# A change to a kernel

A Trainium2 kernel in raw Bass. Each change is traced through the code before it is run; then its result is given, and at the end why.

## The inputs

From the reference program:

~~~python
D_MODEL = 1024
BATCH = 1
SEQ = 256
DEPTH = 1
D_PLE = 256
RWKV_WIDTH = D_MODEL // 2
RWKV_HEAD = 64
RWKV_HEADS = RWKV_WIDTH // RWKV_HEAD
DECAY_LORA = 64
AAA_LORA = 64
GATE_LORA = 128
GN_EPS = RWKV_HEAD * 1e-5
DIFF_WIDTH = D_MODEL // 2
DIFF_HEADS = 4
DIFF_HEAD_DIM = DIFF_WIDTH // DIFF_HEADS // 2
SUBLN_EPS = 1e-5
Q_BLOCK = 128
D_FF = 4 * D_MODEL
NORM_EPS = 1e-6
RWKV_COLS = 3 * RWKV_WIDTH + DECAY_LORA + AAA_LORA + GATE_LORA
ATTN_COLS = 3 * DIFF_WIDTH
GATE_COLS = 2 * D_MODEL
IN_COLS = RWKV_COLS + ATTN_COLS + GATE_COLS
DEPTH_2 = 2
HEAD_DIM = 64
N_HEADS = D_MODEL // HEAD_DIM
D_MIX = N_HEADS * HEAD_DIM
H_A = N_HEADS // 2
H_B = N_HEADS - H_A
H_C = N_HEADS // 2
H_D = N_HEADS - H_C
D_FF_2 = 256 * ((8 * D_MODEL + 3 * 256 - 1) // (3 * 256))
FFN_RES_WEIGHT = 0.5
MOBA_BLOCK = 256
MOBA_TOPK = 3
MOBA_Q_BLOCK = 64
DILATED_BRANCHES = ((128, 1), (512, 4), (2048, 16))
ROPE_THETA = 10000.0
RMS_EPS = 1e-6
N_EVEN = (DEPTH_2 + 1) // 2
def setup_inputs(seed=0):
    out = dict(first_inputs(seed))
    for name, value in second_inputs(seed + 1).items():
        if name != "x":
            out[name + "_2"] = value
    return out
def setup_inputs(seed=0):
    import zlib
    import numpy as np
    out = dict(_drawn_inputs(seed))
    spreads = {}
    factors = {'rwkv_w2': 8.0,
     'rwkv_a0': 3.825,
     'rwkv_a2': 4.428,
     'rwkv_k_k': 7.146,
     'rwkv_k_a': 3.362,
     'rwkv_lnx_w': 3.559,
     'rwkv_lnx_b': 8.0,
     'lam_k1': 2.771,
     'lam_k2': 4.343,
     'norm_ple_g': 8.0,
     'norm_ffn1_2': 4.858,
     'norm_mix_2': 3.583,
     'g_q_b_2': 8.0,
     'g_k_b_2': 8.0,
     'b_f_2': 3.969,
     'g_q_c_2': 8.0,
     'g_k_c_2': 22.07,
     'g_q_d_2': 24.315,
     'g_k_d_2': 23.197,
     'norm_ffn2_2': 5.701}
    for name, (base, spread) in spreads.items():
        noise = np.random.default_rng([zlib.crc32(name.encode()), seed]).standard_normal(out[name].shape)
        drawn = base * np.exp(spread * noise) if base else spread * noise
        out[name] = jnp.asarray(drawn.astype(out[name].dtype))
    for name, factor in factors.items():
        out[name] = (out[name] * factor).astype(out[name].dtype)
    return out
~~~

## The kernel

This version passes the check below. Parts that the changes do not touch are left out, as marked.

~~~python
import math
from contextlib import ExitStack
import numpy as np
import concourse.bass as bass
from concourse import mybir
F = mybir.dt.float32
R = mybir.dt.float32r
ALU = mybir.AluOpType
ACT = mybir.ActivationFunctionType
AX = mybir.AxisListType
S = 256
D = 1024
# ... lines 13 to 36 left out
        per = PIECE // w
# ... lines 38 to 77 left out
    at, n = {}, 0
    for name, w in COLS:
        at[name] = n
# ... lines 81 to 87 left out
    at, n = {}, 0
    for name, w in CONSTS:
        at[name] = (n, w)
# ... lines 91 to 93 left out
    at, n = const_at()
# ... lines 95 to 101 left out
    same = t // 16 == n // 16
# ... lines 103 to 134 left out
    at, n = {}, 0
    for name, w in SMALL:
        at[name] = (n, w)
# ... lines 138 to 141 left out
        self.sem = sem
# ... lines 143 to 149 left out
        self.at = {}
# ... lines 151 to 162 left out
def program(nc, ws, xin, pin, colsin, constin, smallin, rowin, out):
# ... lines 164 to 167 left out
    with ExitStack() as ctx:
# ... lines 169 to 186 left out
        full = [sem(f"bank_full{i}") for i in range(8)]
        free = [sem(f"bank_free{i}") for i in range(8)]
# ... lines 189 to 201 left out
        rwkv_v = Named(sem("rwkv_dve"))
# ... lines 203 to 250 left out
        class Arena:
            def __init__(self, start=0):
                self.p = arena0 + start
            def __call__(self, shape, dt=F):
                size = 4 * int(np.prod(shape[1:]))
                names[0] += 1
                t = at(f"a{names[0]}", shape, dt, self.p)
                self.p += (size + 31) // 32 * 32
                assert self.p <= arena_end, (self.p - arena0, arena_end - arena0)
                return t
            def here(self):
                return self.p - arena0
        banks = [ctx.enter_context(nc.psum_tensor(f"ps{i}", [128, 512], F)) for i in range(8)]
        def K(name, rows=128):
# ... lines 265 to 275 left out
        ident = K("ident")
# ... lines 277 to 282 left out
        def b4(sl):
            return banks[sl.b][:, :].rearrange("p (u n) -> p u n", u=4)
        def b8(sl):
            return banks[sl.b][:, :].rearrange("p (u n) -> p u n", u=8)
        def first4(sl):
            return banks[sl.b][:, 0:256].rearrange("p (u n) -> p u n", u=4)
# ... lines 289 to 292 left out
        ar = Arena()
# ... lines 294 to 297 left out
        AR = ar([128, 4, 2, 2, 128])
        BT = ar([128, 4, 2, 128])
        KT = ar([128, 4, 2, 128])
# ... lines 301 to 319 left out
        YT = BT[:, :, :, :].rearrange("p c b n -> p c (b n)")
        BK0 = Arena(8 * 4 * S)([128, 2, 512])
        BKN = [[BK0[:, 0, :], BK0[:, 1, :]], [nt[0][:, :], nt[1][:, :]]]
        sw_ar, cum_ar, EP_ar, aa_ar, kk_ar, sq_ar = [Arena(keep + n * 16 * S) for n in range(6)]
        SS = [None] + [cum_ar([128, 4, 64]) for _ in range(3)]
        ub_ar = Arena(14 * 4 * S)
        far_ar = Arena(vend + 3 * 16 * S)
        def two(ar_):
# ... lines 328 to 333 stand in the diff
        oaL = Arena(vend + 4 * 16 * S)([128, 4, S], R)
        dar = Arena(vend)
        qT = dar([128, 4, S])
        kTt = dar([128, 4, S])
        vN = dar([128, 2, 512])
        obH = Arena(vend)([128, 4, S], R)
        obL = Arena(vend + 16 * S)([128, 4, S], R)
        gB = Arena(0)([128, 8, S])
# ... lines 342 to 349 left out
        gar = Arena(16 * 1024)
# ... lines 351 to 353 left out
        fa = Arena(0)
# ... lines 355 to 362 left out
        sgt = Arena(0)([128, 2, D])
        ga_ = Arena(0)
# ... lines 365 to 372 left out
        ta = Arena(0)
        amH = ta([128, 8, S], R)
        amL = ta([128, 8, S], R)
        Q = ta([128, 8, S])
        KK = ta([128, 8, S])
# ... lines 378 to 382 left out
        fg_rep = Arena(ta.here())([8, 128])
# ... lines 384 to 409 left out
        def emit(kind, **fields):
            for eng in [k for k in fields if k in due]:
                cur[0] = max(cur[0], due[eng]) + fields.pop(eng)
                due[eng] = cur[0]
                cur[0] += HANDOVER
            fields["kind"] = kind
            script.append(fields)
            return fields
        def take(scratch=False):
            b = idle_banks.pop(0)
            uses[b] += 1
            fills[b] += not scratch
            cur[0] = max(cur[0], bank_due[b])
            return Slot(b, uses[b], fills[b])
        def give(sl):
            idle_banks.append(sl.b)
            bank_due[sl.b] = cur[0]
# ... lines 427 to 429 left out
        def room(n):
            while len(idle_banks) < n:
                yield None
# ... lines 433 to 485 left out
        def cols_step(i, j, u, k, nk, src, slot, needs, wide=False):
# ... lines 487 to 531 left out
        def wide_piece(name, layer, c, needs, begin, evac):
# ... lines 533 to 535 left out
            sls = []
# ... lines 537 to 550 left out
        def wide_runs(name, layer, c, needs, begin, evac):
# ... lines 552 to 555 left out
            sls = [take(), take()]
# ... lines 557 to 566 left out
        runs = [0]
        def wide_two(jobs, needs):
            i0 = next_piece[0]
            sls = {}
# ... lines 571 to 598 left out
        def rows_mat(name, layer, kts, c, width, src, needs, evac, holds=False):
# ... lines 600 to 628 left out
        def rows_into_x(name, layer, kts, src, needs, evac, nm, have=None, turn=0):
# ... lines 630 to 722 left out
        class Norm:
# ... lines 724 to 784 left out
            def rows(self):
# ... lines 786 to 937 left out
        state = {}
# ... lines 939 to 972 left out
        def rwkv_keys():
# ... lines 974 to 984 left out
            for u, sl in enumerate(sums):
# ... lines 986 to 988 left out
            while "table" not in state:
# ... lines 990 to 1002 left out
            while "decays" not in state:
                yield None
            yield "dve"
            rwkv_v.mark("beta", "ab")
            emit("alpha_beta", dve=3.7)
            state["ab"] = cur[0]
# ... lines 1009 to 1013 left out
            rwkv_v.mark("rho", "fade", "rk")
            emit("rho", dve=2.7)
            yield from have(7)
            for q in range(2):
                yield "pe"
                yield from room(1)
                sl = take()
# ... lines 1021 to 1025 left out
            for u in range(2):
                yield "pe"
                yield from room(1)
                sl = take()
# ... lines 1030 to 1033 left out
            state["bonus"] = sl
            for blk in range(2):
                for n in range(2):
                    yield "pe"
                    yield from room(1)
                    sl = take()
                    emit("bk_turn", pe=0.37, n=n, blk=blk, slot=sl, bonus=state["bonus"])
                    yield "act"
# ... lines 1042 to 1047 stand in the diff
            if blk == 1:
                yield from have(7)
            at_ = {}
            def score(l, r, v, outs, over=None):
                yield "pe", state["ab"]
                yield from room(2)
                sls = [take(), take()]
                emit("score", pe=0.62, slots=sls, blk=blk, l=l, r=r, v=rwkv_v.at[v])
                yield "dve"
                emit("score_out", dve=0.65 * len(outs), slots=sls, blk=blk, outs=outs, over=over)
                for sl in sls:
                    give(sl)
                for dst, _ in outs:
                    at_[dst] = sls[1]
            def prods(*jobs, meet=None):
                sls = []
                at = 0.0
                if meet:
                    state["parts", meet, blk] = [part(l, r) for _, l, r, _, _ in jobs]
                for n, (dst, l, r, plus, over) in enumerate(jobs):
                    if meet and blk == 1:
                        while ("met", meet, n) not in state:
                            yield None
                        sl, at = state["met", meet, n]
                    elif meet:
                        while ("parts", meet, 1) not in state:
                            yield None
                        yield "pe"
                        yield from room(2)
                        sl, other = take(), take()
                        emit("prod", pe=1.09, slot=sl, parts=[(sl, *part(l, r)), (other, *state["parts", meet, 1][n])])
                        state["met", meet, n] = other, cur[0]
                    else:
                        yield "pe"
                        yield from room(1)
                        sl = take()
                        emit("prod", pe=1.09, slot=sl, parts=[(sl, *part(l, r))])
                    sls.append(sl)
                done = {}
                for sl, (dst, l, r, plus, over) in zip(sls, jobs):
                    if plus is None:
                        yield "act", at
                        emit("prod_out", act=0.52, slot=sl, blk=blk, dst=dst, over=done.get(over))
                    else:
                        yield "dve", at
                        emit("prod_add", dve=0.6, slot=sl, blk=blk, dst=dst, plus=plus, at_plus=at_.get(plus))
                    give(sl)
                    done[dst] = sl
                at_.update(done)
            def part(l, r):
                return blk, l, r, at_[l], at_[r]
            def with_eye(dst, src, over):
                yield "dve"
                emit("with_eye", dve=0.62, blk=blk, dst=dst, src=src, at=at_[src], over=at_[over], last=at_.get("eye", 0),
                     v=eye_v.add())
                at_["eye"] = eye_v.n
                at_[dst] = Slot(None, eye_v.n, None)
            yield from score("be", "al", "ab", [(0, "dgt")])
            yield from score("al", "be", "ab", [(1, "dgn"), (2, "ofn")])
            yield from with_eye(5, 0, 0)
            yield from prods((3, 0, 1, None, None), (4, 1, 0, None, None))
            if blk == 0:
                yield from prods((0, 3, 5, 5, None), (1, 4, 3, None, None), (5, 3, 4, None, 0), meet="U4")
                yield from prods((4, 1, 0, 0, None), (3, 5, 1, None, None), meet="U8")
            else:
                yield from with_eye(0, 3, 4)
                yield from prods((0, 0, 5, None, None), (1, 4, 3, None, None), (5, 3, 4, None, 0), meet="U4")
                yield from with_eye(4, 1, 5)
                yield from prods((4, 4, 0, None, None), (3, 5, 1, None, None), meet="U8")
            yield from prods((0, 3, 4, 4, None))
            yield from prods((1, 0, 2, None, None), (3, 2, 0, None, None), meet="M")
# ... lines 1119 to 1125 stand in the diff
            yield from room(1)
            sl = take()
            emit("own", pe=1.08, slot=sl, blk=blk, at=at_[2], vn=state["vn"])
# ... lines 1129 to 1135 stand in the diff
        def rwkv_chain():
            old = None
            for blk in range(2):
                while ("mats", blk) not in state:
                    yield None
                at_ = state["mats", blk]
                for q in range(2):
                    w = state["own", blk]
                    if old:
# ... lines 1145 to 1166 stand in the diff
                        yield from room(1)
                        sl = take()
                        emit("state", pe=1.13, slot=sl, blk=blk, q=q, u=w, bk=state["bk", blk])
                        yield "dve"
                        emit("state_out", dve=0.45 + 0.45 * (old is not None), slot=sl, n=2 * blk + q + 1)
                        give(sl)
                        state["s", 2 * blk + q + 1] = old = sl
                state["solved", blk] = w
        def rwkv_out(blk):
            while ("solved", blk) not in state:
                yield None
            at_ = state["mats", blk]
            yield "pe"
            yield from room(1)
            old = take()
            emit("y_old", pe=0.55 + 0.55 * blk, slot=old, blk=blk, s=state["s", 2 * blk + 1])
            yield "act"
            emit("y_old_out", act=0.5, slot=old, blk=blk)
            give(old)
            yield "pe"
            yield from room(2)
            sls = [take(), take()]
            emit("y", pe=1.14, slots=sls, blk=blk, u=[state["u", blk, q] for q in range(2)], rb=at_[3], rk=at_[4])
            yield "dve"
            emit("y_out", dve=0.73, slots=sls, blk=blk, old=old)
            for sl in sls:
# ... lines 1193 to 1195 left out
            emit("gn_sq", act=0.6, blk=blk, y=sls[1])
            yield "pe"
            yield from room(3)
            a, b, g = take(), take(), take()
# ... lines 1200 to 1299 left out
        def shifts():
            for n in range(len(RWKV_ORDER)):
                while len(to_shift) <= n:
# ... lines 1303 to 1311 left out
        def mixers_fill(nm):
            for p, c in enumerate(RWKV_ORDER):
                def shift(sl, c, nxt, p=p):
                    early.append((p, c, sl, cur[0]))
                    if p == 1:
                        nm.rows()
# ... lines 1318 to 1340 left out
                emit("ga", dve=0.7, slot=sl, n=(c - 3328) // 128)
                state["gA", (c - 3328) // 512] = sl
                if nxt:
                    emit_lo(nxt)
            for c in range(3328, 4352, 256):
                yield from cols_piece("w_in", 0, c, "h", nm.h_needs, ga)
            def gb(sl, c, nxt):
                emit("gb", dve=0.7, slot=sl, n=(c - 4352) // 128)
# ... lines 1349 to 1354 stand in the diff
            while "ob" not in state or "gates" not in state:
                yield None
            def pb(sl, c, nxt):
                emit("pb", dve=0.7, slot=sl, n=c // 128, sig=state["sig", "B", c // 512])
                if nxt:
                    emit_lo(nxt)
            for c in range(0, 1024, 512):
                if c:
                    yield "pe"
                    while "oa" not in state:
# ... lines 1365 to 1411 left out
        def swiglu(n, layer, nm, nxt_nm):
            at_ = {}
# ... lines 1414 to 1439 left out
            straight(rows_into_x(f"ffn{n}_w_down_2", layer, 22, "a", lambda k, b: (ff_v.sem, at_[k]), x_add(by_half),
# ... lines 1441 to 1659 left out
        def tensor_program(e):
            def claim(sl):
                if sl.n > 1:
                    e.wait_ge(free[sl.b], sl.n - 1)
            def read_out(sl):
                e.wait_ge(free[sl.b], sl.n)
            def half(n):
                return slice(64 * n, 64 * n + 64)
# ... lines 1668 to 1677 left out
            for s in script:
# ... lines 1679 to 1837 left out
                elif kind == "v_turn":
                    claim(sl)
                    e.wait_ge(c_ready.sem, 7)
                    for c in range(4):
                        t = e.transpose(banks[sl.b][:, 128 * c:128 * c + 128], vT[:, c, 128 * s["q"]:128 * s["q"] + 128], ident)
                    t.then_inc(full[sl.b], 1)
                elif kind == "bonus":
                    u = s["u"]
                    claim(sl)
                    e.wait_ge(rwkv_v.sem, rwkv_v.at["rk"])
# ... lines 1848 to 1851 left out
                elif kind == "bk_turn":
                    claim(sl)
                    read_out(s["bonus"])
                    e.wait_ge(rwkv_v.sem, rwkv_v.at["kap"])
                    src = (BT, KT)[s["n"]]
                    for c in range(4):
                        t = e.transpose(banks[sl.b][:, 128 * c:128 * c + 128], src[:, c, s["blk"], :], ident)
                    t.then_inc(full[sl.b], 1)
                elif kind == "score":
                    for z in s["slots"]:
                        claim(z)
                    e.wait_ge(rwkv_v.sem, s["v"])
                    side = {"al": AR[:, :, s["blk"], 0, :], "rh": AR[:, :, s["blk"], 1, :], "be": BT[:, :, s["blk"], :],
                            "ka": KT[:, :, s["blk"], :]}
                    l, r = side[s["l"]], side[s["r"]]
                    for i in range(4):
                        for g, q in ((0, 0), (1, 1), (0, 1), (1, 0)):
                            z = s["slots"][g]
                            t = e.matmul(banks[z.b][half(q), 64 * i:64 * i + 64], l[half(g), i, half(q)],
                                         r[half(g), i, half(q)], start=True, stop=True)
                            if i == 3 and (g, q) in ((0, 1), (1, 0)):
                                t.then_inc(full[z.b], 1)
                elif kind == "prod":
                    for z, _, _, _, at_l, at_r in s["parts"]:
                        claim(z)
# ... lines 1877 to 1881 left out
                    for h in range(8):
                        for n, (z, blk, l, r, _, _) in enumerate(s["parts"]):
                            for q in range(2):
                                t = e.matmul(banks[z.b][half(q ^ n), 64 * h:64 * h + 64], TB[blk][l][half(q), h, :],
                                             TB[blk][r][half(q), h, :], start=True, stop=True)
                            if h == 7:
                                t.then_inc(full[z.b], 1)
                elif kind == "own":
                    claim(sl)
                    read_out(s["at"])
                    read_out(s["vn"])
                    for h in range(8):
                        for q in range(2):
                            t = e.matmul(banks[sl.b][half(q), 64 * h:64 * h + 64], TB[s["blk"]][2][half(q), h, :],
                                         VN[half(q), s["blk"], head(h)], start=True, stop=True)
                    t.then_inc(full[sl.b], 1)
                elif kind == "from_state":
# ... lines 1899 to 1904 stand in the diff
                                         AR[half(g), i, s["blk"], 0, half(s["q"])], SS[s["n"]][half(g), i, :],
# ... lines 1906 to 1920 stand in the diff
                    read_out(s["u"])
                    blk, rows = s["blk"], half(s["q"])
                    for i in range(4):
                        for g in range(2):
                            h = 4 * g + i
                            o = banks[sl.b][half(g), 64 * i:64 * i + 64]
                            e.matmul(o, BKN[blk][1][rows, head(h)], VN[rows, blk, head(h)], start=True, stop=False)
                            t = e.matmul(o, BKN[blk][0][rows, head(h)], TB[blk][1][rows, h, :], start=False, stop=True)
                    t.then_inc(full[sl.b], 1)
                elif kind == "y_old":
                    blk = s["blk"]
                    claim(sl)
                    read_out(s["s"])
                    for q in range(1 - blk, 2):
                        for i in range(4):
                            for g in range(2):
                                c = slice(128 * i + 64 * q, 128 * i + 64 * q + 64)
                                t = e.matmul(banks[sl.b][half(g), c], SS[2 * blk + q][half(g), i, :],
                                             AR[half(g), i, blk, 1, half(q)], start=True, stop=True)
                    t.then_inc(full[sl.b], 1)
                elif kind == "y":
                    blk = s["blk"]
                    for z in s["slots"]:
                        claim(z)
                    for x in s["u"] + [s["rb"], s["rk"]]:
                        read_out(x)
                    for i in range(4):
                        for g in range(2):
                            h = 4 * g + i
                            for q, z in enumerate(s["slots"]):
                                e.matmul(banks[z.b][half(g), 64 * i:64 * i + 64], VN[half(q), blk, head(h)],
                                         TB[blk][4][half(q), h, :], start=True, stop=False)
                            for q, z in enumerate(s["slots"]):
                                t = e.matmul(banks[z.b][half(g), 64 * i:64 * i + 64], TB[blk][1][half(q), h, :],
                                             TB[blk][3][half(q), h, :], start=False, stop=True)
                                if h == 7:
                                    t.then_inc(full[z.b], 1)
                elif kind == "gn_sum":
                    blk, a, b, g = s["blk"], s["a"], s["b"], s["g"]
                    tok = slice(128 * blk, 128 * blk + 128)
                    for x in (a, b, g):
                        claim(x)
# ... lines 1963 to 1969 left out
                elif kind == "d_soft":
                    h = s["h"]
                    for z in s["slots"]:
                        claim(z)
# ... lines 1974 to 2020 left out
                elif kind == "sb_z":
# ... lines 2022 to 2026 left out
                    for c0, k0, q0, q1 in ((0, 0, 0, 256), (256, 128, 128, 256)):
                        for p, z in enumerate(s["slots"]):
                            rows = slice(64 * p, 64 * p + 64)
                            t = e.matmul(banks[z.b][:, c0:c0 + q1 - q0], KK[rows, m, k0:k0 + 128], Q[rows, m, q0:q1],
# ... lines 2031 to 2033 left out
                elif kind == "sb_sum":
                    e.wait_ge(head_v.sem, s["v"])
                    for p, c in enumerate(s["slots"]):
                        claim(c)
                        o = banks[c.b]
                        parts = EH[s["m"] % 2][:, p, :], EL[s["i"]][:, p, :]
                        for n, E in enumerate(parts):
                            e.matmul(o[:, 0:256], ntri, E[:, 0:256], start=n == 0, stop=False)
                        for n, E in enumerate(parts):
                            e.matmul(o[:, 128:256], nones, E[:, 256:384], start=False, stop=n == 1)
                        for n, E in enumerate(parts):
                            t = e.matmul(o[:, 256:384], ntri, E[:, 256:384], start=n == 0, stop=n == 1)
                        t.then_inc(full[c.b], 1)
                elif kind == "soft":
                    m = s["m"]
                    for z in s["slots"]:
                        claim(z)
                    e.wait_ge(s["q_at"][0], s["q_at"][1])
                    e.wait_ge(s["k_at"][0], s["k_at"][1])
                    if s["fg"]:
                        e.wait_ge(fg_v.sem, s["fg"])
                        for p, z in enumerate(s["slots"]):
                            h, rows = 2 * m + p, slice(64 * p, 64 * p + 64)
                            e.matmul(banks[z.b][:, 0:384], bc(selr[rows, h:h + 1], 1, 128), fgb[rows, :], start=True,
                                     stop=False)
                    for q, (a0, a1) in enumerate(((0, 128), (128, 384))):
                        for p, z in enumerate(s["slots"]):
                            rows = slice(64 * p, 64 * p + 64)
                            t = e.matmul(banks[z.b][:, a0:a1], Q[rows, m, 128 * q:128 * q + 128], KK[rows, m, 0:a1 - a0],
# ... lines 2063 to 2065 left out
                elif kind == "soft_turn":
                    e.wait_ge(head_v.sem, s["w"])
                    for p, c in enumerate(s["slots"]):
                        claim(c)
                        for i in range(3):
                            t = e.transpose(banks[c.b][:, 128 * i:128 * i + 128], Eb[s["i"]][:, p, 128 * i:128 * i + 128],
                                            ident)
                        t.then_inc(full[c.b], 1)
                elif kind == "pv":
                    m = s["m"]
                    claim(sl)
                    e.wait_ge(s["et"][0], s["et"][1])
                    e.wait_ge(s["vv"][0], s["vv"][1])
                    for b, c0, q0 in ((0, 0, 0), (1, 256, 128)):
                        for p in range(2):
                            h = 2 * m + p
                            t = e.matmul(banks[sl.b][64 * p:64 * p + 64, q0:256], VV[:, b, 64 * h:64 * h + 64],
                                         ETb[s["i"]][:, p, c0:c0 + 256 - q0], start=b == 0, stop=b == 1)
# ... lines 2084 to 2089 stand in the diff
                e.wait_ge(free[sl.b], sl.n)
            def after_own():
                own[0] += 1
                e.wait_ge(act_own, own[0])
            e.dma_start(const[:, 0:256], constin[:, 0:256]).then_inc(ident_in, 16)
            e.dma_start(cols[:, :], colsin).then_inc(first_in, 16)
            for s in script:
                kind = s["kind"]
                sl = s.get("slot")
                if kind == "hi":
# ... lines 2100 to 2103 left out
                    n = slice(0 if j else PIECE // 2, PIECE)
                    e.copy(hi[j % NSPL][:, n], raw[j % NRAW][:, n]).then_inc(hi_ready, 1)
                elif kind == "first_hi":
                    n = slice(0, PIECE // 2)
                    e.wait_ge(first_raw, 16)
                    e.copy(hi[0][:, n], raw[0][:, n]).then_inc(first_hi, 1)
                elif kind == "n_part":
                    b, h = s["b"], s["h"]
                    read_out(sl)
                    e.copy(HH[:, 4 * h:4 * h + 4, 128 * b:128 * b + 128], n4[s["n"] % 2]).then_inc(h_hi.sem, 1)
# ... lines 2114 to 2130 left out
                elif kind == "f_stat":
                    b, h = s["b"], s["h"]
                    o = slice(512 * h, 512 * h + 512)
# ... lines 2134 to 2147 left out
                elif kind == "lora_out":
# ... lines 2149 to 2151 left out
                    for u in range(2):
                        o = slice(256 * u, 256 * u + 256)
# ... lines 2154 to 2189 left out
                elif kind == "v_out":
                    ready(sl)
                    e.copy(VN[:, s["q"], :], banks[sl.b][:, :]).then_inc(free[sl.b], 1)
                elif kind == "bk_out":
                    ready(sl)
                    e.copy(BKN[s["blk"]][s["n"]], banks[sl.b][:, :]).then_inc(free[sl.b], 1)
                elif kind == "prod_out":
                    if s["over"]:
                        read_out(s["over"])
                    ready(sl)
                    e.copy(TB[s["blk"]][s["dst"]][:, :, :], b8(sl)).then_inc(free[sl.b], 1)
# ... lines 2201 to 2210 stand in the diff
                    e.copy(YT[:, :, 128 * s["blk"] + first:128 * s["blk"] + 128],
                           b4(sl)[:, :, first:128]).then_inc(free[sl.b], 1)
                elif kind == "gn_sq":
                    blk = s["blk"]
                    read_out(s["y"])
                    e.activation(m2[blk], YT[:, :, 128 * blk:128 * blk + 128], ACT.Square).then_inc(rwkv_a.sem, 1)
                elif kind == "gn_mean":
                    blk = s["blk"]
                    ready(s["b"])
                    e.activation(m1[blk], b4(s["a"]), ACT.Copy, scale=1.0 / 64)
                    e.activation(m2[blk], b4(s["a"]), ACT.Square, scale=1.0 / 64).then_inc(free[s["a"].b], 1)
# ... lines 2222 to 2234 left out
                elif kind == "oa_hi":
                    read_out(s["gated"])
                    e.copy(oaH[:, :, 128 * s["blk"]:128 * s["blk"] + 128], m1[s["blk"]]).then_inc(rwkv_a.sem, 1)
# ... lines 2238 to 2246 left out
                elif kind == "d_turned":
                    ready(sl)
                    e.copy(ETs[:, :], banks[sl.b][:, 0:384]).then_inc(free[sl.b], 1)
# ... lines 2250 to 2258 left out
                elif kind == "d_hi":
                    e.wait_ge(diff_v.sem, s["v"])
                    e.copy(obH[:, s["h"], :], oT[:, :]).then_inc(diff_a.sem, 1)
# ... lines 2262 to 2271 left out
                elif kind == "pa":
                    n = s["n"]
                    e.wait_ge(merge_v.sem, s["v"])
                    e.copy(mH[:, n:n + 2, :], gA[:, n:n + 2, :]).then_inc(merge_a.sem, 1)
                elif kind == "half":
# ... lines 2277 to 2279 left out
                    e.copy(half_to[s["to"]][s["j"]][:, s["u"], :], b2(sl)[:, 1, :]).then_inc(half_a.sem, 1)
                elif kind == "relu":
                    n = s["n"]
                    e.wait_ge(ff_v.sem, s["v_r"])
                    e.copy(sH[:, n:n + 2, :], rl[(n // 2) % 2][:, :, :]).then_inc(ff_a.sem, 1)
                elif kind == "p_split":
                    e.wait_ge(p_in, 16)
                    e.copy(pH[:, :, :], pr[:, :, :]).then_inc(ple_a.sem, 1)
                elif kind == "ple":
                    ready(sl)
                    e.copy(plo[:, s["b"], 512 * s["h"]:512 * s["h"] + 512], banks[sl.b][:, :]).then_inc(free[sl.b], 1)
# ... lines 2291 to 2298 left out
                elif kind == "up":
                    m = s["m"]
                    e.wait_ge(ff_v.sem, s["v_u"])
                    e.copy(aH[:, m:m + 2, :], sgm[s["j"]][:, :, :]).then_inc(ff_a.sem, 1)
# ... lines 2303 to 2316 left out
                elif kind == "qn_out":
                    dst = (Q if s["qk"] == "Q" else KK)[:, s["n0"]:s["n0"] + 4, 128 * s["b"]:128 * s["b"] + 128]
                    ready(sl)
                    e.activation(dst, b4(sl), ACT.Copy, scale=s["scale"]).then_inc(free[sl.b], 1)
# ... lines 2321 to 2325 left out
                elif kind == "fg_w":
                    e.copy(selr[:, 0:8], K("sel"))
                    e.copy(wfh[:, :], SM("wf")).then_inc(fg_a.sem, 1)
# ... lines 2329 to 2336 left out
                elif kind == "sb_log":
                    E, ET = Eb[s["i"]], ETb[s["i"]]
                    for p, z in enumerate(s["slots"]):
                        ready(z)
                        e.copy(ET[:, p, :], banks[z.b][:, 0:384]).then_inc(free[z.b], 1)
# ... lines 2342 to 2348 left out
                elif kind == "sb_hi":
# ... lines 2350 to 2356 left out
                    e.copy(EH[s["m"] % 2][:, :, :], Eb[s["i"]][:, :, :]).then_inc(head_a.sem, 1)
# ... lines 2358 to 2370 left out
                elif kind == "turn_out":
                    for p, c in enumerate(s["slots"]):
                        ready(c)
                        e.copy(ETb[s["i"]][:, p, :], banks[c.b][:, 0:384]).then_inc(free[c.b], 1)
                elif kind == "o_hi":
                    ready(sl)
                    e.copy(amH[:, s["m"], :], banks[sl.b][:, 0:256]).then_inc(head_a.sem, 1)
        def vector_program(e):
            own = [0]
            def ready(sl):
                e.wait_ge(full[sl.b], sl.f)
            def read_out(sl):
                e.wait_ge(free[sl.b], sl.n)
            def after_own():
                own[0] += 1
                e.wait_ge(dve_own, own[0])
# ... lines 2387 to 2399 left out
            def add_halves(s, to):
                kind, j = s["kind"], s.get("j", s.get("n", 0) // 2 % 2)
                for u, x in enumerate((s["other"], s["slot"])):
                    e.wait_ge(half_a.sem, s["halves"][u])
                    e.tensor_tensor(to[:, u, :], b2(x)[:, 0, :], half_to[kind][j][:, u, :], ALU.add).then_inc(free[x.b], 1)
# ... lines 2405 to 2413 left out
            for s in script:
# ... lines 2415 to 2422 left out
                elif kind == "n_part":
# ... lines 2424 to 2430 left out
                    e.tensor_tensor(n4[n % 2], b4(sl), bc(g, 2, 128), ALU.mult).then_inc(free[sl.b], 1)
# ... lines 2432 to 2437 left out
                elif kind == "n_diag":
# ... lines 2439 to 2441 left out
                    e.tensor_scalar(dg[:, 1, :], ident, rstd[1], None, ALU.mult).then_inc(diag_ready.sem, 1)
# ... lines 2443 to 2453 left out
                    e.wait_ge(fin_a.sem, s["row"])
# ... lines 2455 to 2467 left out
                    e.wait_ge(factors.sem, s["at"])
# ... lines 2469 to 2512 left out
                elif kind == "alpha_beta":
                    e.wait_ge(rwkv_v.sem, rwkv_v.at["kk"])
                    e.wait_ge(rwkv_a.sem, rwkv_a.at["in"])
                    e.tensor_tensor(AR[:, :, :, 0, :], kk2, sw2, ALU.mult).then_inc(dve_own, 1)
# ... lines 2517 to 2528 left out
                elif kind == "rho":
                    e.wait_ge(c_ready.sem, 5)
                    e.wait_ge(rwkv_a.sem, max(rwkv_a.at["ep"], rwkv_a.at["emid"]))
                    e.tensor_tensor(AR[:, :, :, 1, :], r2, EP[:, :, :, :], ALU.mult).then_inc(rwkv_v.sem, 1)
# ... lines 2533 to 2545 left out
                elif kind == "score_out":
                    if s["over"]:
                        read_out(s["over"])
                    e.wait_ge(rwkv_v.sem, rwkv_v.at["ab"])
# ... lines 2550 to 2554 left out
                            t = e.tensor_tensor(TB[s["blk"]][dst][:, 4 * g:4 * g + 4, :], first4(z), bm(mask), ALU.mult)
                        t.then_inc(free[z.b], 1)
                    read_out(s["slots"][0])
                elif kind == "with_eye":
                    T = TB[s["blk"]]
# ... lines 2560 to 2563 left out
                    e.tensor_tensor(T[s["dst"]][:, :, :], T[s["src"]][:, :, :], bm("eye", 8),
                                    ALU.add).then_inc(eye_v.sem, 1)
                elif kind == "prod_add":
                    T = TB[s["blk"]]
# ... lines 2568 to 2576 left out
                    e.tensor_tensor(T[s["dst"]][:, :, :], b8(sl), plus, ALU.add).then_inc(free[sl.b], 1)
                elif kind == "from_out":
                    rows = slice(64 * s["q"], 64 * s["q"] + 64)
                    read_out(s["own"])
                    for g, z in enumerate(s["slots"]):
                        w = TB[s["blk"]][1][rows, 4 * g:4 * g + 4, :]
                        ready(z)
                        e.tensor_tensor(w, first4(z)[rows, :, :], w, ALU.add).then_inc(free[z.b], 1)
                    read_out(s["slots"][0])
                elif kind == "y_out":
                    blk = s["blk"]
                    read_out(s["old"])
                    for q, z in enumerate(s["slots"]):
# ... lines 2590 to 2592 left out
                        if 2 * blk + q == 0:
                            e.tensor_copy(y, first4(z)).then_inc(free[z.b], 1)
                        else:
                            e.tensor_tensor(y, first4(z), y, ALU.add).then_inc(free[z.b], 1)
# ... lines 2597 to 2622 left out
                elif kind == "gn_gate":
# ... lines 2624 to 2628 left out
                    e.tensor_tensor(m1[blk], m1[blk], b4(sl), ALU.mult).then_inc(free[sl.b], 1)
# ... lines 2630 to 2765 left out
                elif kind == "qk_a":
                    dst = (Q if s["qk"] == "Q" else KK)[:, s["n"]:s["n"] + 2, :]
                    ready(sl)
                    e.scalar_tensor_tensor(dst, b2(sl), s["scale"], RB2, ALU.mult, ALU.mult).then_inc(free[sl.b], 1)
# ... lines 2770 to 2817 left out
                elif kind == "fg_sum":
# ... lines 2819 to 2826 left out
                    e.tensor_copy(fg_rep[:, :].rearrange("p (o n) -> p o n", o=4),
                                  bc(K("ident", 8)[:, 0:32].rearrange("p (o n) -> p o n", o=1), 1, 4)).then_inc(fg_v.sem, 1)
                elif kind == "fg_out":
# ... lines 2830 to 2833 left out
                    for p in (32, 96):
                        rows = slice(p, p + 32)
                        low = fgb[rows, 128:384]
                        e.tensor_tensor(low, banks[sl.b][rows, 0:256], low.bitcast(F), ALU.subtract).then_inc(
# ... lines 2838 to 2884 left out
        def gpsimd_program(e):
            own = [0]
            def after_own(t):
                t.then_inc(pool_own, 1)
                own[0] += 1
                e.wait_ge(pool_own, own[0])
# ... lines 2891 to 2918 left out
                    e.wait_ge(fin_v.sem, s["sums"])
# ... lines 2920 to 2926 left out
        def sync_program(e):
# ... lines 2928 to 2939 left out
            for s in script:
# ... lines 2941 to 2965 left out
                elif kind == "store":
                    for n, (from_, v) in enumerate(s["x"]):
                        o = slice(512 * (n % 2), 512 * (n % 2) + 512)
                        e.wait_ge(from_, v)
# ... lines 2970 to 3005 left out
    for n, src in (("gq", "g_q_b_2"), ("gk", "g_k_b_2"), ("gqd", "g_q_d_2"), ("gkd", "g_k_d_2")):
# ... lines 3007 to 3032 left out
~~~

## The check

Each version is built for the chip and then run in the instruction-level simulator with its race detector on. The run must end, and the outputs must be finite and agree with the reference within bounds. A version can fail by a data race, a semaphore race, a deadlock, NaN or inf, wrong values, a read of memory that it has not written, or a refusal by the build. The simulator fills memory that was never written with NaN and refuses most reads of bytes that still belong to an earlier tile.

## Change 1, to the kernel above

~~~diff
--- before.py
+++ after.py
@@ -328,6 +328,9 @@
             return [ar_([128, 8, 64]) for _ in range(2)]
         TB = [two(far_ar) + two(far_ar) + two(aa_ar), two(ub_ar) + two(sw_ar) + two(kk_ar)]
         assert ub_ar.here() <= low
+        alpha_ar = Arena(0)
+        for blk in range(2):
+            TB[blk].append(alpha_ar([128, 8, 64]))
         m1 = [TB[blk][4][:, :, :].rearrange("p (c m) n -> p c (m n)", m=2) for blk in range(2)]
         m2 = [TB[blk][5][:, :, :].rearrange("p (c m) n -> p c (m n)", m=2) for blk in range(2)]
         oaH = Arena(vend + 3 * 16 * S)([128, 4, S], R)
@@ -1042,6 +1045,15 @@
                     emit("bk_out", act=0.56, n=n, blk=blk, slot=sl)
                     give(sl)
                     state["bk", blk] = sl
+            for blk in range(2):
+                yield "pe"
+                yield from room(1)
+                sl = take()
+                emit("al_turn", pe=0.37, blk=blk, slot=sl)
+                yield "act"
+                emit("al_out", act=0.56, blk=blk, slot=sl)
+                give(sl)
+                state["al", blk] = sl
         def rwkv_block(blk):
             while "ab" not in state:
                 yield None
@@ -1119,7 +1131,7 @@
             yield from prods((4, 1, 3, "eye", None))
             yield from prods((5, 1, 4, 4, None))
             last = at_[5]
-            while ("bk", 1) not in state:
+            while ("al", 1) not in state:
                 yield None
             yield from score("ka", "al", "kap", [(2, "over")])
             yield "pe"
@@ -1129,7 +1141,19 @@
             yield "act"
             emit("own_out", act=0.6, slot=sl, blk=blk)
             give(sl)
-            state["own", blk] = sl
+            at_[1], at_[6] = sl, state["al", blk]
+            yield from prods((2, 0, 1, None, None), (3, 0, 6, None, None), meet="T")
+            yield from prods((1, 5, 2, None, None), meet="U")
+            state["own", blk] = at_[1]
+            yield "pe"
+            yield from room(2)
+            sls = [take(), take()]
+            emit("fold", pe=0.6, slots=sls, blk=blk, at=at_[3], at_5=at_[5])
+            yield "act"
+            emit("fold_out", act=0.7, slots=sls, blk=blk)
+            for sl in sls:
+                give(sl)
+            state["fold", blk] = sls[1]
             yield from score("be", "rh", "rho", [(3, "incl")])
             yield from score("ka", "rh", "rho", [(4, "incl")], last)
             state["mats", blk] = at_
@@ -1145,22 +1169,13 @@
                         yield "pe"
                         yield from room(2)
                         sls = [take(), take()]
-                        emit("from_state", pe=0.65, slots=sls, blk=blk, q=q, n=2 * blk + q, old=old)
+                        emit("from_state", pe=0.65, slots=sls, blk=blk, q=q, n=2 * blk + q, old=old,
+                             fold=state["fold", blk])
                         yield "dve"
                         emit("from_out", dve=0.76, slots=sls, blk=blk, q=q, own=w)
                         for sl in sls:
                             give(sl)
                         w = sls[1]
-                    for k, (m, src, dst) in enumerate(((0, 1, 2), (5, 2, 1))):
-                        yield "pe"
-                        yield from room(1)
-                        sl = take()
-                        from_, to = q ^ (blk & k), q ^ (blk & 1 - k)
-                        emit("solve", pe=1.05, slot=sl, blk=blk, from_=from_, to=to, m=m, src=src, at_m=at_[m], at_src=w)
-                        yield "act"
-                        emit("solve_out", act=0.57, slot=sl, blk=blk, to=to, dst=dst)
-                        give(sl)
-                        w = sl
                     state["u", blk, q] = w
                     if (blk, q) != (1, 1):
                         yield "pe"
@@ -1349,6 +1364,9 @@
                 state["gB", (c - 4352) // 512] = sl
                 if nxt:
                     emit_lo(nxt)
+            yield "pe"
+            while ("fold", 1) not in state:
+                yield None
             for c in range(4352, 5376, 256):
                 yield from cols_piece("w_in", 0, c, "h", nm.h_needs, gb)
             yield "pe"
@@ -1899,6 +1917,7 @@
                     for z in s["slots"]:
                         claim(z)
                     read_out(s["old"])
+                    read_out(s["fold"])
                     for i in range(4):
                         for g, z in enumerate(s["slots"]):
                             t = e.matmul(banks[z.b][half(s["q"]), 64 * i:64 * i + 64],
@@ -1906,15 +1925,26 @@
                                          start=True, stop=True)
                             if i == 3:
                                 t.then_inc(full[z.b], 1)
-                elif kind == "solve":
+                elif kind == "al_turn":
                     claim(sl)
-                    read_out(s["at_m"])
-                    read_out(s["at_src"])
-                    m, src, rows = TB[s["blk"]][s["m"]], TB[s["blk"]][s["src"]], half(s["from_"])
-                    for h in range(8):
-                        t = e.matmul(banks[sl.b][half(s["to"]), 64 * h:64 * h + 64], m[rows, h, :], src[rows, h, :],
-                                     start=True, stop=True)
+                    e.wait_ge(rwkv_v.sem, rwkv_v.at["ab"])
+                    for c in range(4):
+                        t = e.transpose(banks[sl.b][:, 128 * c:128 * c + 128], AR[:, c, s["blk"], 0, :], ident)
                     t.then_inc(full[sl.b], 1)
+                elif kind == "fold":
+                    blk = s["blk"]
+                    for z in s["slots"]:
+                        claim(z)
+                    read_out(s["at"])
+                    read_out(s["at_5"])
+                    for i in range(4):
+                        for g in range(2):
+                            for q, z in enumerate(s["slots"]):
+                                rows = half(q ^ blk)
+                                t = e.matmul(banks[z.b][half(g), 64 * i:64 * i + 64], TB[blk][3][rows, 4 * g + i, :],
+                                             TB[blk][5][rows, 4 * g + i, :], start=True, stop=True)
+                                if (i, g) == (3, 1):
+                                    t.then_inc(full[z.b], 1)
                 elif kind == "state":
                     claim(sl)
                     read_out(s["bk"])
@@ -2084,6 +2114,8 @@
                     t.then_inc(full[sl.b], 1)
         def scalar_program(e):
             own = [0]
+            def half(n):
+                return slice(64 * n, 64 * n + 64)
             def ready(sl):
                 e.wait_ge(full[sl.b], sl.f)
             def read_out(sl):
@@ -2201,10 +2233,15 @@
                 elif kind == "own_out":
                     ready(sl)
                     e.copy(TB[s["blk"]][1][:, :, :], b8(sl)).then_inc(free[sl.b], 1)
-                elif kind == "solve_out":
-                    rows = slice(64 * s["to"], 64 * s["to"] + 64)
-                    ready(sl)
-                    e.copy(TB[s["blk"]][s["dst"]][rows, :, :], b8(sl)[rows, :, :]).then_inc(free[sl.b], 1)
+                elif kind == "al_out":
+                    e.wait_ge(rwkv_v.sem, rwkv_v.at["rk"])
+                    ready(sl)
+                    e.copy(TB[s["blk"]][6][:, :, :].rearrange("p (g i) d -> p g i d", g=2),
+                           banks[sl.b][:, :].rearrange("p (i g d) -> p g i d", g=2, d=64)).then_inc(free[sl.b], 1)
+                elif kind == "fold_out":
+                    for q, z in enumerate(s["slots"]):
+                        ready(z)
+                        e.copy(AR[:, :, s["blk"], 0, half(q)], first4(z)).then_inc(free[z.b], 1)
                 elif kind == "y_old_out":
                     first = 64 * (1 - s["blk"])
                     ready(sl)
~~~

### Trace

1. The hunks, in order.
   - `alpha_ar = Arena(0)` appends TB[blk][6], two fp32 tiles of 8*64*4 = 2048 B, at arena bytes 0..4096.
   - `rwkv_keys` gains `al_turn`/`al_out` for blk 0 and 1, and state["al", blk].
   - `rwkv_block` waits for ("al", 1). After `own` it gains prods "T" and "U", then `fold`/`fold_out`.
   - `rwkv_chain` loses `solve`/`solve_out`, and `from_state` gains `fold`.
   - `mixers_fill` waits for ("fold", 1) before the gb columns.
   - The tensor and scalar programs get the matching bodies. Scalar gets `half`.

2. Algebra. The old path was u = TB5ᵀ(TB0ᵀ(own + alphaᵀS)). In the new one, T gives TB2 = TB0ᵀ·own and TB3 = TB0ᵀ·alphaN, with alphaN (token rows) in TB6. U gives TB1 = TB5ᵀTB2. `fold` gives TB3ᵀTB5, shape [d, token], stored over AR's alpha; `from_state` then yields (fold)ᵀS = TB5ᵀTB0ᵀalphaN·S. `from_out` adds this to TB1. The two forms agree.

3. Do the halves agree for blk 1? `prod` writes `half(q ^ n)`, so a met product of blk 1 swaps halves. The removed code used `from_, to = q ^ (blk & k), q ^ (blk & 1-k)`: TB0 and own straight, TB5 swapped. T takes straight 0, 1, 6 and leaves 2, 3 swapped; U takes swapped 5, 2 and leaves 1 straight. `fold` reads `rows = half(q ^ blk)` of 3 and 5, both swapped for blk 1. All parities match, and `from_out` finds TB1 straight.

4. Head order in `al_out`. `al_turn` puts AR[:, c] at columns 128c, each 64g + d, so the bank is (i g d). The copy reads `"p (i g d) -> p g i d"` into `"p (g i) d -> p g i d"`, giving head 4g+i, the order in `score_out` (`4 * g:4 * g + 4`). Partition plus three free dims on each side, fp32, PSUM to SBUF on ScalarE: legal. `fold` writes `half(g)`, column 64i for head 4g+i, and `first4(z)` [128,4,64] goes to AR[:, :, blk, 0, half(q)], also [128,4,64]. Correct.

5. Does `al_out` destroy live bytes at 0..4096? The allocations at lines 294 to 297 are left out, so the old owner is not shown. `al_out` waits for rwkv_v "rk", the last mark of `rho`, and for full of `al_turn`. `al_turn` follows v_turn, bonus and bk_turn on TensorE, and bk_turn waits for "kap" and `read_out(s["bonus"])`. MATMULs complete in program order per the Trainium skill's TensorE page, so PE readers of the bonus product and DVE work through "kap" are finished. No printed line reads those bytes later.

6. gB is Arena(0), 8*256*4 = 8192 B, so it covers TB6; BK0 starts at 8192 and does not meet it. Can `gb` write before T reads TB6? The new `while ("fold", 1) not in state` places gb's matmuls behind both folds in the script. The DVE write follows its bank's full, raised by PE after T's reads. T's waits on at_l, at_r stand at lines 1877 to 1881, left out; the field is now at_[6], a Slot like the others.

7. WAR and WAW on the TB tiles, blk 0.
   - T overwrites TB2 through ACT after full; `own` read TB2 earlier on PE.
   - TB3's old reader is prod (4, 1, 3), also earlier on PE.
   - U overwrites TB1 after T read it on PE.
   - The later score (3, "incl") writes TB3 from DVE after the score's full, and that score follows `fold`, which did `read_out(s["at"])`. So T's ACT write and fold's PE read of TB3 are both behind it.
   - m2 aliases TB5, written by `gn_sq` after y_out, which is behind U and `fold` on PE.

8. AR's alpha is overwritten by `fold_out`. Printed readers are the scores with "al", `al_turn` and `from_state`. For a block, the first two precede `fold` on PE, and `ready(z)` covers them. `from_state` has `read_out(s["fold"])` with sls[1]. Does that cover the copy from sls[0]? Both are ACT copies in program order on a strict FIFO queue, but issue order alone does not show completion. The completion order in question is the one `state` already needs: it reads both BKN[blk][0] and [1] and waits only for the n=1 slot. The Trainium skill does not say outright that ACT completes in order, so this rests on the precedent in that code and remains a small risk. DVE's forms end with `read_out(s["slots"][0])`; `fold_out` has none.

9. Waits that went with `solve`: at_m and at_src. `state` now waits `u`. For blk 0, q 0, that is the U slot, incremented by prod_out; for its other two trips it is from_out's sls[1], and from_out itself waits `read_out(s["own"])`, the U slot. `y` waits both u, rb and rk, with at_[3] replaced by the later score slot. Each TB1 read has a producer waited for.

10. PSUM conflicts inside `fold`: bank z_q receives only row tile half(q ^ blk), at column tiles g = 0, 1. Different row tiles never share a bank. The increment at (3, 1) is the last matmul of each bank, one per take, so full counts agree.

11. Deadlock? T at blk 0 waits for ("parts", "T", 1), set when blk 1 enters T; blk 1 needs only ("al", 1) and its own banks. T holds at most 4 banks, against 6 for U4 with three jobs. U holds 2. `fold` takes 2 and gives both. `mixers_fill` parks after the ga columns, when the RWKV columns are already emitted, and fold needs neither gates nor ga. No cycle appears in the printed lines.

12. Operands: AR and ident are fp32 for the transpose; TB[6] exists before m1, m2 are built, with indices 4 and 5 unchanged. 4096 B at arena 0 stays below BK0 at 8192, so space is untouched.

13. Weighing: no certain fault found. The riskiest access is TB6 over the arena's first 4096 bytes, closed by `rwkv_v.at["rk"]` before and the ("fold", 1) gate after. The remaining doubts are the left-out owner of those bytes and the single-slot wait for `fold_out`. The forecast is a pass; a data race would be the first failure otherwise.

Verdict before the run: it passes the check (chance of passing: 77 in 100).

### Result

The version passed the check. It also gave the right result on a Trainium2 chip.

## Why change 1 passed

A near version failed with a data race:

~~~text
PsumBankConflict: PSUM bank conflict (core 0): PE WRITE(ps3) and the earlier PE WRITE(ps3) both use PSUM bank 3, partitions 0-31, and nothing orders them: the earlier instruction is PE instruction #1426 and engine PE is only synchronized with PE instructions through #1360. PSUM collision: two Tensor Engine matmuls from different row tiles (stationary operands at SBUF partitions 0 and 64, tiling mode 64x64) write the same PSUM bank quadrant (partitions 0-63 and 0-63) without ordering. The PE array runs different row tiles of one tiling mode concurrently; on trn2 this is NRT error 1004 (PSUM_COLLISION) at 4 or more fp32 columns per matmul and silently wrong sums at 1-2 columns.
[cut]
~~~

From that version to this one (the hunks that bear on the fault; one other is left out):

~~~diff
--- before.py
+++ after.py
@@ -1147,11 +1147,12 @@
             state["own", blk] = at_[1]
             yield "pe"
-            yield from room(1)
-            sl = take()
-            emit("fold", pe=0.55, slot=sl, blk=blk, at=at_[3], at_5=at_[5])
+            yield from room(2)
+            sls = [take(), take()]
+            emit("fold", pe=0.6, slots=sls, blk=blk, at=at_[3], at_5=at_[5])
             yield "act"
-            emit("fold_out", act=0.56, slot=sl, blk=blk)
-            give(sl)
-            state["fold", blk] = sl
+            emit("fold_out", act=0.7, slots=sls, blk=blk)
+            for sl in sls:
+                give(sl)
+            state["fold", blk] = sls[1]
             yield from score("be", "rh", "rho", [(3, "incl")])
             yield from score("ka", "rh", "rho", [(4, "incl")], last)
@@ -1933,15 +1934,16 @@
                 elif kind == "fold":
                     blk = s["blk"]
-                    claim(sl)
+                    for z in s["slots"]:
+                        claim(z)
                     read_out(s["at"])
                     read_out(s["at_5"])
                     for i in range(4):
-                        for q in range(2):
-                            rows = half(q ^ blk)
-                            for g in range(2):
-                                o = slice(128 * i + 64 * q, 128 * i + 64 * q + 64)
-                                t = e.matmul(banks[sl.b][half(g), o], TB[blk][3][rows, 4 * g + i, :],
+                        for g in range(2):
+                            for q, z in enumerate(s["slots"]):
+                                rows = half(q ^ blk)
+                                t = e.matmul(banks[z.b][half(g), 64 * i:64 * i + 64], TB[blk][3][rows, 4 * g + i, :],
                                              TB[blk][5][rows, 4 * g + i, :], start=True, stop=True)
-                    t.then_inc(full[sl.b], 1)
+                                if (i, g) == (3, 1):
+                                    t.then_inc(full[z.b], 1)
                 elif kind == "state":
                     claim(sl)
@@ -2236,6 +2240,7 @@
                            banks[sl.b][:, :].rearrange("p (i g d) -> p g i d", g=2, d=64)).then_inc(free[sl.b], 1)
                 elif kind == "fold_out":
-                    ready(sl)
-                    e.copy(AR[:, :, s["blk"], 0, :], b4(sl)).then_inc(free[sl.b], 1)
+                    for q, z in enumerate(s["slots"]):
+                        ready(z)
+                        e.copy(AR[:, :, s["blk"], 0, half(q)], first4(z)).then_inc(free[z.b], 1)
                 elif kind == "y_old_out":
                     first = 64 * (1 - s["blk"])
~~~

The easiest place to break is the PSUM target of `fold`. It reads both token halves, so its matmuls come from two row tiles, `half(0)` and `half(1)`. In this version `rows = half(q ^ blk)` and `banks[z.b]` are both chosen by the same `q`. Each bank therefore receives one row tile only, at column tiles `half(g)`. The `claim(z)` loop orders each bank against its former user, and `(i, g) == (3, 1)` raises each bank's full at its own last matmul.

The near version took a single slot and wrote columns `128 * i + 64 * q` of it. Both row tiles thus wrote the same partitions `half(g)` of one bank, with no wait between them. The message reports exactly that shape: PE against PE on ps3, stationary operands at partitions 0 and 64, tiling mode 64x64. It names no kind, but the near version's printed `fold` has matmuls of exactly that shape, and the repair moves them to one bank per row tile. Disjoint columns did not help.

The deciding rule is in the message and on the Trainium skill's PSUM page: different row tiles of one tiling mode may not write one bank × quadrant at the same time, and software must order them.

The trace in hindsight. The forecast was right. Step 10 decided it: one row tile per bank in `fold`, the very point on which the near version failed. Step 13 nevertheless ranked TB6 over the first 4096 arena bytes as the riskiest access.

One step says more than the code shows: step 6 places gb behind "both folds", but the gate waits only for ("fold", 1). What TB6 needs still holds, because blk 1 reaches its fold only after blk 0 has emitted the T products of both blocks. The byte sizes (2048, 4096, 8192), the bank counts (4, 6, 2) and the half parities recount correctly.

Step 5 rested on an unprinted owner of the low arena bytes, and step 11 partly on unprinted columns. The passing check settles in the simulator that no race or deadlock arises there, and that the single `sls[1]` wait doubted in step 8 is accepted by its race detector. The chip gave the right result, which does not prove ACT completion order in general.

To carry over. When a change adds matmuls whose operands start at partitions 0 and 64, check that the two row tiles of one tiling mode write different PSUM banks or different quadrants of a bank, or are ordered by a wait or an explicit drain; disjoint columns of one bank quadrant are not enough.
